# A change to a kernel

A Trainium2 kernel in Tile. Each change is traced through the code before it is run; then its result is given, and at the end why.

## The reference

~~~python
import math
import jax, jax.numpy as jnp
from jax import lax
import numpy as np
D_MODEL = 1024
BATCH = 1
SEQ = 2048
DEPTH = 1
N_META = 16
N_HEADS = 16
HEAD_DIM = 64
D_ATTN = N_HEADS * HEAD_DIM
D_CONV = D_MODEL
CONV_K = 31
Q_BLOCK = 128
LN_EPS = 1e-5
DEEPNORM_ALPHA = (2.0 * DEPTH) ** 0.25
DEEPNORM_BETA = (8.0 * DEPTH) ** -0.25
SPLITS = (D_ATTN, D_ATTN, D_ATTN,
          D_ATTN,
          D_CONV, D_CONV,
          D_CONV,
          D_MODEL, D_MODEL)
D_IN = sum(SPLITS)
kernel_name = "stickbreak_conformer_gated_hybrid"
def layer_norm(x, g, b):
    xf = x.astype(jnp.float32)
    mu = jnp.mean(xf, axis=-1, keepdims=True)
    var = jnp.mean(jnp.square(xf - mu), axis=-1, keepdims=True)
    return ((xf - mu) * lax.rsqrt(var + LN_EPS) * g.astype(jnp.float32)
            + b.astype(jnp.float32)).astype(x.dtype)
def stick_breaking_block(q_blk, k_pre, v_pre, q_start):
    nq, nk = q_blk.shape[2], k_pre.shape[2]
    z = jnp.einsum('bhqd,bhkd->bhqk', q_blk, k_pre).astype(jnp.float32) * (HEAD_DIM ** -0.5)
    q_pos = q_start + jnp.arange(nq)
    k_pos = jnp.arange(nk)
    mask = k_pos[None, :] < q_pos[:, None]
    log_beta = jax.nn.log_sigmoid(z)
    log_1m_beta = jnp.where(mask, log_beta - z, 0.0)
    csum = jnp.cumsum(log_1m_beta, axis=-1)
    suffix = csum[..., -1:] - csum
    attn = jnp.where(mask, jnp.exp(log_beta + suffix), 0.0)
    out = jnp.einsum('bhqk,bhkd->bhqd', attn, v_pre.astype(jnp.float32))
    return out.astype(q_blk.dtype)
def stick_breaking_attention(q, k, v):
    length = q.shape[2]
    bounds = [0, *range(N_META, length, Q_BLOCK), length]
    outs = []
    for lo, hi in zip(bounds[:-1], bounds[1:]):
        outs.append(stick_breaking_block(q[:, :, lo:hi], k[:, :, :hi], v[:, :, :hi], lo))
    return jnp.concatenate(outs, axis=2)
def causal_depthwise_conv(u, w, b):
    y = lax.conv_general_dilated(
        u, w[:, None, :].astype(u.dtype), window_strides=(1,), padding=[(CONV_K - 1, 0)],
        dimension_numbers=('NWC', 'WIO', 'NWC'), feature_group_count=u.shape[-1])
    return y + b
def hybrid_layer(x, w_in, dw_w, dw_b, conv_ln_g, conv_ln_b, w_attn_out, w_conv_out,
                 w_out, post_ln_g, post_ln_b):
    bsz, length, _ = x.shape
    proj = x @ w_in
    idx = np.cumsum(SPLITS)[:-1].tolist()
    q, k, v, z_a, u_c, g_c, z_c, gate_a, gate_c = jnp.split(proj, idx, axis=-1)
    def heads(t):
        return t.reshape(bsz, length, N_HEADS, HEAD_DIM).transpose(0, 2, 1, 3)
    o = stick_breaking_attention(heads(q), heads(k), heads(v))
    o = o.transpose(0, 2, 1, 3).reshape(bsz, length, D_ATTN)
    y_a = (o * jax.nn.silu(z_a)) @ w_attn_out
    u = u_c * jax.nn.sigmoid(g_c)
    c = causal_depthwise_conv(u, dw_w, dw_b)
    c = jax.nn.silu(layer_norm(c, conv_ln_g, conv_ln_b))
    y_c = (c * jax.nn.silu(z_c)) @ w_conv_out
    h = jax.nn.sigmoid(gate_a) * y_a + jax.nn.sigmoid(gate_c) * y_c
    out = h @ w_out
    return layer_norm(DEEPNORM_ALPHA * x + out, post_ln_g, post_ln_b)
def setup_inputs(seed: int = 0) -> dict:
    key = jax.random.key(seed)
    ks = jax.random.split(key, 16)
    f32 = jnp.float32
    x = jax.random.normal(ks[0], (BATCH, SEQ, D_MODEL), f32)
    meta_tokens = jax.random.normal(ks[1], (N_META, D_MODEL), f32)
    emb_ln_g = 1.0 + 0.02 * jax.random.normal(ks[2], (D_MODEL,), f32)
    emb_ln_b = 0.02 * jax.random.normal(ks[3], (D_MODEL,), f32)
    w_in = jax.random.normal(ks[4], (DEPTH, D_MODEL, D_IN), f32) * D_MODEL ** -0.5
    v_lo = 2 * D_ATTN
    col_scale = jnp.ones((D_IN,), f32).at[v_lo:v_lo + D_ATTN].set(DEEPNORM_BETA)
    w_in = w_in * col_scale
    dw_w = jax.random.normal(ks[5], (DEPTH, CONV_K, D_CONV), f32) * CONV_K ** -0.5
    dw_b = 0.02 * jax.random.normal(ks[6], (DEPTH, D_CONV), f32)
    conv_ln_g = 1.0 + 0.02 * jax.random.normal(ks[7], (DEPTH, D_CONV), f32)
    conv_ln_b = 0.02 * jax.random.normal(ks[8], (DEPTH, D_CONV), f32)
    w_attn_out = jax.random.normal(ks[9], (DEPTH, D_ATTN, D_MODEL), f32) * (D_ATTN ** -0.5 * DEEPNORM_BETA)
    w_conv_out = jax.random.normal(ks[10], (DEPTH, D_CONV, D_MODEL), f32) * (D_CONV ** -0.5 * DEEPNORM_BETA)
    w_out = jax.random.normal(ks[11], (DEPTH, D_MODEL, D_MODEL), f32) * (D_MODEL ** -0.5 * DEEPNORM_BETA)
    post_ln_g = 1.0 + 0.02 * jax.random.normal(ks[12], (DEPTH, D_MODEL), f32)
    post_ln_b = 0.02 * jax.random.normal(ks[13], (DEPTH, D_MODEL), f32)
    return {"x": x, "meta_tokens": meta_tokens, "emb_ln_g": emb_ln_g, "emb_ln_b": emb_ln_b,
            "w_in": w_in, "dw_w": dw_w, "dw_b": dw_b, "conv_ln_g": conv_ln_g,
            "conv_ln_b": conv_ln_b, "w_attn_out": w_attn_out, "w_conv_out": w_conv_out,
            "w_out": w_out, "post_ln_g": post_ln_g, "post_ln_b": post_ln_b}
def reference(x, meta_tokens, emb_ln_g, emb_ln_b, w_in, dw_w, dw_b, conv_ln_g, conv_ln_b,
              w_attn_out, w_conv_out, w_out, post_ln_g, post_ln_b):
    bsz = x.shape[0]
    meta = jnp.broadcast_to(meta_tokens.astype(x.dtype)[None], (bsz, N_META, x.shape[-1]))
    h = jnp.concatenate([meta, x], axis=1)
    h = layer_norm(h, emb_ln_g, emb_ln_b)
    for layer in range(DEPTH):
        h = hybrid_layer(h, w_in[layer], dw_w[layer], dw_b[layer], conv_ln_g[layer],
                         conv_ln_b[layer], w_attn_out[layer], w_conv_out[layer],
                         w_out[layer], post_ln_g[layer], post_ln_b[layer])
    return h[:, N_META:]
_first_inputs = setup_inputs
def setup_inputs(seed=0):
    import zlib
    import numpy as np
    out = dict(_first_inputs(seed))
    spreads = {}
    factors = {'meta_tokens': 8.0,
     'emb_ln_g': 2.777,
     'emb_ln_b': 2.991,
     'dw_b': 8.0,
     'conv_ln_g': 8.0,
     'conv_ln_b': 8.0,
     'post_ln_g': 2.891,
     'post_ln_b': 2.747}
    for name, (base, spread) in spreads.items():
        noise = np.random.default_rng([zlib.crc32(name.encode()), seed]).standard_normal(out[name].shape)
        drawn = base * np.exp(spread * noise) if base else spread * noise
        out[name] = __import__('jax').numpy.asarray(drawn.astype(out[name].dtype))
    for name, factor in factors.items():
        out[name] = (out[name] * factor).astype(out[name].dtype)
    return out
_narrow_inputs = setup_inputs
def setup_inputs(seed=0):
    out = dict(_narrow_inputs(seed))
    wider = {'conv_ln_g': 5.7, 'conv_ln_b': 5.87, 'post_ln_g': 3.25, 'post_ln_b': 3.25}
    for name, times in wider.items():
        mean = out[name].mean()
        out[name] = (mean + times * (out[name] - mean)).astype(out[name].dtype)
    return out
_drawn_inputs = setup_inputs
def setup_inputs(seed=0):
    import zlib
    import numpy as np
    out = dict(_drawn_inputs(seed))
    spreads = {}
    factors = {}
    for name, (base, spread) in spreads.items():
        noise = np.random.default_rng([zlib.crc32(name.encode()), seed]).standard_normal(out[name].shape)
        drawn = base * np.exp(spread * noise) if base else spread * noise
        out[name] = __import__('jax').numpy.asarray(drawn.astype(out[name].dtype))
    for name, factor in factors.items():
        out[name] = (out[name] * factor).astype(out[name].dtype)
    return out
~~~

## The kernel

This version passes the check below.

~~~python
from contextlib import ExitStack, contextmanager
import numpy as np
import concourse.bacc as bacc
import concourse.bass as bass
import concourse.tile as tile
from concourse import mybir
from concourse._compat import with_exitstack
from concourse.bass_utils import run_bass_kernel_spmd
from concourse.masks import make_identity
F32 = mybir.dt.float32
F32R = mybir.dt.float32r
AF = mybir.ActivationFunctionType
ALU = mybir.AluOpType
PSUM = bass.MemoryType.PSUM
DRAM = bass.MemoryType.DRAM
P = 128
D = 1024
KC = D // P
SEQ = 2048
META = 16
HALF = 1024
HD = 64
NPAIR = 8
TAPS = 31
EPS = 1e-5
ALPHA = 2.0 ** 0.25
HIGH = 4000
LOW = 4000
SCALE = HD ** -0.5
@with_exitstack
def tile_stickbreak_hybrid(ctx: ExitStack, tc: tile.TileContext, t, out: bass.AP):
    nc = tc.nc
    const = ctx.enter_context(tc.tile_pool(name="const", bufs=1))
    dram = ctx.enter_context(tc.tile_pool(name="dram", bufs=1, space=DRAM))
    wp = ctx.enter_context(tc.tile_pool(name="wp", bufs=2))
    xp = ctx.enter_context(tc.tile_pool(name="xp", bufs=1))
    sgp = ctx.enter_context(tc.tile_pool(name="sgp", bufs=2))
    psp = ctx.enter_context(tc.tile_pool(name="psp", bufs=2, space=PSUM))
    def bank(tag, bufs):
        return psp.tile([P, 512], F32, tag=tag, bufs=bufs, name="ps_" + tag)
    xn_d = dram.tile([SEQ, D], F32, name="xn_d")
    k_d = dram.tile([NPAIR, 2, P, META + HALF], F32R, name="k_d")
    v_d = dram.tile([META + SEQ, D], F32, name="v_d")
    og_d = dram.tile([D, SEQ], F32, name="og_d")
    c_d = dram.tile([D, SEQ], F32, name="c_d")
    zc_d = dram.tile([D, SEQ], F32, name="zc_d")
    ga_d = dram.tile([D, SEQ], F32, name="ga_d")
    gc_d = dram.tile([D, SEQ], F32, name="gc_d")
    h_d = dram.tile([D, SEQ], F32, name="h_d")
    ident = const.tile([P, P], F32, name="ident")
    make_identity(nc, ident)
    ones = const.tile([P, P], F32, name="ones")
    nc.vector.memset(ones, 1.0 / D)
    eps = const.tile([P, 1], F32, name="eps")
    nc.vector.memset(eps, EPS)
    dww = const.tile([P, KC, TAPS], F32, name="dww")
    vec = const.tile([P, 3, KC], F32, name="vec")
    tail = const.tile([P, KC, TAPS - 1], F32, name="tail")
    with tc.tile_pool(name="setup", bufs=1) as sp:
        rows = sp.tile([TAPS, D], F32, name="rows")
        nc.sync.dma_start(out=rows, in_=t["dw_w"][0])
        vrow = sp.tile([3 * KC, P], F32, name="vrow")
        for i, n in enumerate(("dw_b", "conv_ln_g", "conv_ln_b")):
            nc.sync.dma_start(out=vrow[i * KC:(i + 1) * KC, :],
                              in_=t[n].rearrange("o (k p) -> (o k) p", p=P))
        tp = bank("aT", 2)
        for k in range(KC):
            nc.tensor.transpose(tp[:, k * 32:k * 32 + TAPS], rows[:, k * P:(k + 1) * P], ident[0:TAPS, 0:TAPS])
        nc.vector.tensor_copy(dww, tp[:, 0:KC * 32].rearrange("p (k c) -> p k c", c=32)[:, :, 0:TAPS])
        tp = bank("aT", 2)
        nc.tensor.transpose(tp[:, 0:3 * KC], vrow, ident[0:3 * KC, 0:3 * KC])
        nc.vector.tensor_copy(vec, tp[:, 0:3 * KC].rearrange("p (a k) -> p a k", k=KC))
    @contextmanager
    def background():
        tc.cur_priority += LOW
        yield
        tc.cur_priority -= LOW
    def newton_rstd(pool, n, var, shape, eng=None):
        eng = eng or nc.vector
        ve = pool.tile(shape, F32, tag=n + "_v", name=n + "_v", bufs=1)
        nc.vector.tensor_scalar(ve, var, EPS, None, ALU.add)
        r = pool.tile(shape, F32, tag=n + "_r", name=n + "_r", bufs=1)
        nc.scalar.activation(r, ve, AF.Sqrt)
        nc.vector.reciprocal(r, r)
        q = pool.tile(shape, F32, tag=n + "_q", name=n + "_q", bufs=1)
        eng.tensor_tensor(q, r, r, ALU.mult)
        eng.tensor_tensor(q, q, ve, ALU.mult)
        nc.vector.tensor_scalar(q, q, -0.5, 1.5, ALU.mult, ALU.add)
        eng.tensor_tensor(r, r, q, ALU.mult)
        return r
    def row_stats(pool, xt, n):
        st = pool.tile([P, 2, 6], F32, tag="st", name="st", bufs=2)
        for g in range(2):
            nc.vector.bn_stats(st[0:n, g, :], xt[0:n, g * 512:(g + 1) * 512])
        mv = pool.tile([P, 2], F32, tag="mv", name="mv", bufs=2)
        nc.vector.bn_aggr(mv[0:n], st[0:n])
        ve = pool.tile([P, 1], F32, tag="rs_v", name="rs_v", bufs=2)
        nc.vector.tensor_scalar(ve[0:n], mv[0:n, 1:2], EPS, None, ALU.add)
        r = pool.tile([P, 1], F32, tag="rs_r", name="rs_r", bufs=2)
        nc.scalar.activation(r[0:n], ve[0:n], AF.Sqrt)
        nc.vector.reciprocal(r[0:n], r[0:n])
        q = pool.tile([P, 1], F32, tag="rs_q", name="rs_q", bufs=2)
        nc.vector.scalar_tensor_tensor(q[0:n], r[0:n], r[0:n], ve[0:n], ALU.mult, ALU.mult)
        nc.vector.tensor_scalar(q[0:n], q[0:n], -0.5, 1.5, ALU.mult, ALU.add)
        nc.vector.tensor_tensor(r[0:n], r[0:n], q[0:n], ALU.mult)
        return mv, r
    def bcast(pool, src, name):
        b = pool.tile([P, D], F32, tag=name, name=name, bufs=1)
        nc.sync.dma_start(out=b, in_=src.rearrange("(o d) -> o d", o=1).broadcast_to([P, D]))
        return b
    def split_w(src, shape=(KC, P)):
        raw = wp.tile([P, *shape], F32, tag="raw", name="raw")
        nc.sync.dma_start(out=raw, in_=src)
        wh = wp.tile([P, *shape], F32R, tag="wh", name="wh")
        nc.scalar.copy(wh, raw)
        wl = wp.tile([P, *shape], F32R, tag="wl", name="wl")
        nc.gpsimd.tensor_tensor(wl, raw, wh.bitcast(F32), ALU.subtract)
        return wh, wl
    w_in = t["w_in"][0].rearrange("(k p) c -> p k c", p=P)
    def w_chunk(seg, i):
        c = seg * D + i * P
        return split_w(w_in[:, :, c:c + P])
    def mm3(ps, w, xh, xl, c0, n, wk=lambda a, k: a[:, k, :]):
        wh, wl = w
        for k in range(KC):
            xhk, xlk = xh[:, k, c0:c0 + n], xl[:, k, c0:c0 + n]
            nc.tensor.matmul(ps, wk(wh, k), xhk, start=(k == 0), stop=False)
            nc.tensor.matmul(ps, wk(wh, k), xlk, start=False, stop=False)
            nc.tensor.matmul(ps, wk(wl, k), xhk, start=False, stop=(k == KC - 1))
    def alloc_x():
        xh = xp.tile([P, KC, META + HALF], F32R, tag="xh", name="xh")
        xl = xp.tile([P, KC, META + HALF], F32R, tag="xl", name="xl")
        return xh, xl
    def build_tile(pool, g, b, xh, xl, src, n, col, dst):
        xt = pool.tile([P, D], F32, tag="bx", name="bx", bufs=2)
        nc.sync.dma_start(out=xt[0:n], in_=src)
        mv, r = row_stats(pool, xt, n)
        xn = pool.tile([P, D], F32, tag="bn", name="bn", bufs=1)
        nc.vector.tensor_scalar(xn[0:n], xt[0:n], mv[0:n, 0:1], r[0:n], ALU.subtract, ALU.mult)
        nc.gpsimd.tensor_tensor(xn[0:n], xn[0:n], g[0:n], ALU.mult)
        nc.vector.tensor_tensor(xn[0:n], xn[0:n], b[0:n], ALU.add)
        if dst is not None:
            nc.sync.dma_start(out=dst, in_=xn[0:n])
        for q in range(2):
            tp = bank("aT", 2)
            for k in range(4):
                nc.tensor.transpose(tp[:, k * n:(k + 1) * n],
                                    xn[0:n, (4 * q + k) * P:(4 * q + k + 1) * P], ident[0:n, 0:n])
            tv = tp[:, 0:4 * n].rearrange("p (k c) -> p k c", c=n)
            hi = xh[:, 4 * q:4 * q + 4, col:col + n]
            nc.scalar.copy(hi, tv)
            nc.vector.tensor_tensor(xl[:, 4 * q:4 * q + 4, col:col + n], tv, hi.bitcast(F32), ALU.subtract)
    def build(pool, hf, xh, xl):
        g = bcast(pool, t["emb_ln_g"], "eg")
        b = bcast(pool, t["emb_ln_b"], "eb")
        off = META if hf == 0 else 0
        if hf == 0:
            build_tile(pool, g, b, xh, xl, t["meta_tokens"], META, 0, None)
        for i in range(HALF // P):
            r0 = hf * HALF + i * P
            build_tile(pool, g, b, xh, xl, t["x"][0, r0:r0 + P, :], P, off + i * P, xn_d[r0:r0 + P, :])
    def gate_evac(ps, i, c0, n, kind):
        sg = sgp.tile([P, 512], F32, tag="sg", name="sg")
        nc.scalar.activation(sg[:, 0:n], ps, AF.Sigmoid)
        if kind == "zc":
            nc.vector.tensor_tensor(sg[:, 0:n], ps, sg[:, 0:n], ALU.mult)
        dst = {"zc": zc_d, "ga": ga_d, "gc": gc_d}[kind]
        nc.sync.dma_start(out=dst[i * P:(i + 1) * P, c0:c0 + n], in_=sg[:, 0:n])
    SEG = {"zc": 6, "ga": 7, "gc": 8}
    def gates(hf, xh, xl, items, n=512):
        off = META if hf == 0 else 0
        for (kind, i) in items:
            w = w_chunk(SEG[kind], i)
            for c in range(0, HALF, n):
                ps = bank("mm", 2)[:, 0:n]
                mm3(ps, w, xh, xl, off + c, n)
                gate_evac(ps, i, hf * HALF + c, n, kind)
    def phase_a(hf, xh, xl, fillers):
        off = META if hf == 0 else 0
        ntok = HALF + off
        kchunks = [(0, 348), (348, 346), (694, 346)] if hf == 0 else [(0, 512), (512, 512)]
        kbase = 0 if hf == 0 else META + HALF
        nblk = 8 * (hf + 1)
        with tc.tile_pool(name=f"pa{hf}", bufs=1) as pa:
            d1 = pa.tile([P, 4 * 273], F32, name="d1")
            nc.gpsimd.memset(d1, 0.0)
            def proj_v(g):
                wv = w_in[:, :, 2 * D + g * 256:2 * D + (g + 1) * 256]
                w0 = split_w(wv[:, 0:4, :], (4, 256))
                w1 = split_w(wv[:, 4:8, :], (4, 256))
                tiles = ([(0, META, 0)] if hf == 0 else []) + [
                    (off + i * P, P, META + hf * HALF + i * P) for i in range(8)]
                for (c0, rows_, pos) in tiles:
                    ps = bank("mm", 2)[:, 0:256]
                    for k in range(KC):
                        wh, wl = (w0, w1)[k // 4]
                        a, b = xh[:, k, c0:c0 + P], xl[:, k, c0:c0 + P]
                        nc.tensor.matmul(ps, a, wh[:, k % 4, :], start=(k == 0), stop=False)
                        nc.tensor.matmul(ps, b, wh[:, k % 4, :], start=False, stop=False)
                        nc.tensor.matmul(ps, a, wl[:, k % 4, :], start=False, stop=(k == KC - 1))
                    vs = pa.tile([P, 256], F32, tag="vs", name="vs", bufs=3 - 2 * hf)
                    nc.scalar.copy(vs[0:rows_], ps[0:rows_])
                    nc.sync.dma_start(out=v_d[pos:pos + rows_, g * 256:(g + 1) * 256], in_=vs[0:rows_])
            def proj_k(p):
                w = w_chunk(1, p)
                ks = [pa.tile([P, META + HALF * (hf + 1)], F32R, tag=f"k{h}", name=f"k{h}", bufs=2) for h in range(2)]
                if hf == 1:
                    for h in range(2):
                        nc.gpsimd.dma_start(out=ks[h][:, 0:META + HALF], in_=k_d[p, h])
                for (c, n) in kchunks:
                    ps = bank("mm", 2)[:, 0:n]
                    mm3(ps, w, xh, xl, c, n)
                    for h in range(2):
                        a = slice(h * HD, (h + 1) * HD)
                        o = slice((1 - h) * HD, (2 - h) * HD)
                        dst = ks[h][:, kbase + c:kbase + c + n]
                        nc.scalar.copy(dst[a], ps[a])
                        nc.vector.tensor_tensor(dst[o], ps[a], dst[a].bitcast(F32), ALU.subtract)
                if hf == 0:
                    for h in range(2):
                        nc.sync.dma_start(out=k_d[p, h].bitcast(F32), in_=ks[h][:, 0:META + HALF].bitcast(F32))
                return ks
            def proj_q(p, ci):
                w = w_chunk(0, p)
                qs = [[pa.tile([P, 512], F32R, tag=f"q{h}{s}{ci}", name=f"q{h}{s}{ci}") for s in range(2)]
                      for h in range(2)]
                ps = bank("mm", 2)
                mm3(ps, w, xh, xl, off + ci * 512, 512)
                for h in range(2):
                    a = slice(h * HD, (h + 1) * HD)
                    o = slice((1 - h) * HD, (2 - h) * HD)
                    hi, lo = qs[h]
                    nc.scalar.copy(hi[a], ps[a])
                    nc.vector.tensor_tensor(lo[a], ps[a], hi[a].bitcast(F32), ALU.subtract)
                    nc.scalar.copy(hi[o], ps[a])
                    nc.vector.tensor_tensor(lo[o], ps[a], hi[a].bitcast(F32), ALU.subtract)
                return qs
            def proj_z(p):
                w = w_chunk(3, p)
                za = []
                for c in (0, 512):
                    ps = bank("mm", 2)
                    mm3(ps, w, xh, xl, off + c, 512)
                    sg = sgp.tile([P, 512], F32, tag="sg", name="sg")
                    nc.scalar.activation(sg, ps, AF.Sigmoid)
                    z = pa.tile([P, 512], F32, tag="za", name="za", bufs=3)
                    nc.vector.tensor_tensor(z, ps, sg, ALU.mult)
                    za.append(z)
                return za
            def load_v(p):
                vt = pa.tile([P, nblk, P], F32, tag="vt", name="vt", bufs=2)
                nc.sync.dma_start(
                    out=vt[:, 0:nblk, :],
                    in_=v_d[META:META + nblk * P, p * P:(p + 1) * P].rearrange("(b r) c -> r b c", r=P))
                vm = pa.tile([32, P], F32, tag="vm", name="vm", bufs=2)
                nc.gpsimd.memset(vm, 0.0)
                for h in range(2):
                    nc.sync.dma_start(out=vm[h * META:(h + 1) * META, h * HD:(h + 1) * HD],
                                      in_=v_d[0:META, p * P + h * HD:p * P + (h + 1) * HD])
                return vt, vm
            def attention(p, ci, ks, qs, vt, vm, za):
                for m in range(4 * hf + 2 * ci, 4 * hf + 2 * ci + 2):
                    o_ps = bank("o", 1)[:, 0:256]
                    prev = None
                    for j in range(m, -1, -1):
                        diag, low = j == m, j == 0
                        m0 = META if low else 0
                        nk = 256 + m0
                        ks0 = META + 256 * j - m0
                        f = pa.tile([P, 4 * 273], F32, tag="f", name="f", bufs=2)
                        b = pa.tile([P, 4 * 273], F32, tag="b", name="b", bufs=2)
                        f = f[:, 0:4 * (nk + 1)].rearrange("p (s c) -> p s c", s=4)
                        b = b[:, 0:4 * (nk + 1)].rearrange("p (s c) -> p s c", s=4)
                        for h in range(2):
                            z = None
                            for q in range(2):
                                if low or q == 0:
                                    z = bank("z", 3)
                                z0 = 0 if low else q * 256
                                tq = 2 * m + q - 8 * hf - 4 * ci
                                tk = slice(tq * P, (tq + 1) * P)
                                for s in range(2):
                                    nc.tensor.matmul(z[:, z0:z0 + nk], qs[h][s][:, tk], ks[h][:, ks0:ks0 + nk],
                                                     start=(s == 0), stop=(s == 1))
                                if low:
                                    nc.scalar.activation(f[:, 2 * h + q, 0:nk], z[:, 0:nk], AF.Sigmoid, scale=-SCALE)
                                    nc.scalar.activation(b[:, 2 * h + q, 0:nk], z[:, 0:nk], AF.Sigmoid, scale=SCALE)
                            if not low:
                                zv = z.rearrange("p (q c) -> p q c", q=2)
                                nc.scalar.activation(f[:, 2 * h:2 * h + 2, 0:nk], zv, AF.Sigmoid, scale=-SCALE)
                                nc.scalar.activation(b[:, 2 * h:2 * h + 2, 0:nk], zv, AF.Sigmoid, scale=SCALE)
                        nc.gpsimd.memset(f[:, :, nk:nk + 1], 0.0)
                        if diag:
                            for x, fill in ((f, 1.0), (b, 0.0)):
                                xv = x[:, :, m0:m0 + 256].rearrange("p (h q) c -> p h q c", h=2)
                                nc.gpsimd.affine_select(out=xv, in_=xv, pattern=[[0, 2], [P, 2], [-1, 256]],
                                                        compare_op=ALU.is_gt, fill=fill, base=0,
                                                        channel_multiplier=1)
                        dv = d1[:, 0:4 * (nk + 1)].rearrange("p (s c) -> p s c", s=4)
                        if diag:
                            nc.vector.memset(dv[:, :, nk:nk + 1], 1.0)
                        else:
                            if low:
                                nc.vector.memset(d1[:, 0:4 * 257].rearrange("p (s c) -> p s c", s=4)[:, :, 256:257], 0.0)
                            nc.vector.tensor_copy(dv[:, :, nk:nk + 1], prev[:, :, 0:1])
                        ff = f.rearrange("p s c -> p (s c)")[:, ::-1]
                        dd = d1[:, 0:4 * (nk + 1)][:, ::-1]
                        nc.vector.tensor_tensor_scan(ff, ff, dd, 0.0, ALU.mult, ALU.add)
                        if low:
                            nc.vector.memset(dv[:, :, nk:nk + 1], 0.0)
                        nc.vector.tensor_tensor(b[:, :, m0:nk], b[:, :, m0:nk], f[:, :, m0 + 1:nk + 1], ALU.mult)
                        if low:
                            am = pa.tile([P, 2, 32], F32, tag="am", name="am", bufs=2)
                            nc.vector.tensor_tensor(
                                am.rearrange("p q (h c) -> p h q c", h=2),
                                b[:, :, 0:META].rearrange("p (h q) c -> p h q c", h=2),
                                f[:, :, 1:META + 1].rearrange("p (h q) c -> p h q c", h=2), ALU.mult)
                        prev = f
                        aT = []
                        for h in range(2):
                            tp = bank("aT", 2)
                            for blk in range(2):
                                for q in range(2):
                                    if diag and blk > q:
                                        continue
                                    c = m0 + blk * P
                                    nc.tensor.transpose(tp[:, (2 * blk + q) * P:(2 * blk + q + 1) * P],
                                                        b[:, 2 * h + q, c:c + P], ident)
                            a = pa.tile([P, 512], F32, tag="at", name="at", bufs=4 - hf)
                            if diag:
                                nc.scalar.copy(a[:, 0:256], tp[:, 0:256])
                                nc.scalar.copy(a[:, 384:512], tp[:, 384:512])
                            else:
                                nc.scalar.copy(a, tp)
                            aT.append(a)
                        for blk in range(2):
                            q0 = P if diag and blk else 0
                            for h in range(2):
                                hs = slice(h * HD, (h + 1) * HD)
                                nc.tensor.matmul(o_ps[hs, q0:256], vt[:, 2 * j + blk, hs],
                                                 aT[h][:, blk * 256 + q0:(blk + 1) * 256],
                                                 start=(diag and blk == 0), stop=False)
                        if low:
                            tp = bank("aT", 2)
                            for q in range(2):
                                nc.tensor.transpose(tp[0:32, q * P:(q + 1) * P], am[:, q, :], ident)
                            a = pa.tile([32, 256], F32, tag="atm", name="atm", bufs=1)
                            nc.scalar.copy(a, tp[0:32, 0:256])
                            nc.tensor.matmul(o_ps, vm, a, start=False, stop=True)
                    g0 = (m % 2) * 256
                    og = pa.tile([P, 256], F32, tag="og", name="og", bufs=2)
                    nc.vector.tensor_tensor(og, o_ps, za[ci][:, g0:g0 + 256], ALU.mult)
                    nc.sync.dma_start(out=og_d[p * P:(p + 1) * P, m * 256:(m + 1) * 256], in_=og)
            def conv(i):
                wg = w_chunk(5, i)
                wu = w_chunk(4, i)
                u = pa.tile([P, TAPS - 1 + HALF], F32, tag="u", name="u", bufs=2 - hf)
                pad = TAPS - 1 - off
                if hf == 0:
                    nc.gpsimd.memset(u[:, 0:pad], 0.0)
                else:
                    nc.gpsimd.tensor_copy(u[:, 0:pad], tail[:, i, :])
                for (c, n) in kchunks:
                    ps = bank("mm", 2)[:, 0:n]
                    mm3(ps, wg, xh, xl, c, n)
                    sg = sgp.tile([P, 512], F32, tag="sg", name="sg")
                    nc.scalar.activation(sg[:, 0:n], ps, AF.Sigmoid)
                    ps = bank("mm", 2)[:, 0:n]
                    mm3(ps, wu, xh, xl, c, n)
                    nc.vector.tensor_tensor(u[:, pad + c:pad + c + n], ps, sg[:, 0:n], ALU.mult)
                if hf == 0:
                    nc.gpsimd.tensor_copy(tail[:, i, :], u[:, HALF:HALF + TAPS - 1])
                acc = pa.tile([P, HALF], F32, tag="acc", name="acc", bufs=2 - hf)
                with background():
                    nc.vector.tensor_scalar(acc, u[:, 0:HALF], dww[:, i, 0:1], vec[:, 0, i:i + 1],
                                            ALU.mult, ALU.add)
                    for k in range(1, TAPS):
                        nc.vector.scalar_tensor_tensor(acc, u[:, k:k + HALF], dww[:, i, k:k + 1], acc,
                                                       ALU.mult, ALU.add)
                    nc.sync.dma_start(out=c_d[i * P:(i + 1) * P, hf * HALF:(hf + 1) * HALF], in_=acc)
            print("free A", tc_free(tc))
            def prep(p):
                if p % 2 == 0:
                    proj_v(p // 2)
                ks = proj_k(p)
                vt, vm = load_v(p)
                za = proj_z(p)
                return ks, vt, vm, za
            cur = prep(0)
            qs = [proj_q(0, 0), proj_q(0, 1)]
            for p in range(NPAIR):
                more = p + 1 < NPAIR
                ks, vt, vm, za = cur
                with tc.high_priority(HIGH):
                    attention(p, 0, ks, qs[0], vt, vm, za)
                    attention(p, 1, ks, qs[1], vt, vm, za)
                if more:
                    cur = prep(p + 1)
                    q0 = proj_q(p + 1, 0)
                conv(p)
                gates(hf, xh, xl, fillers.get(p, []))
                if more:
                    qs = [q0, proj_q(p + 1, 1)]
    def phase_b(hf, nxt, between):
        with tc.tile_pool(name=f"pb{hf}", bufs=1) as pb:
            def small(tag, bufs=2):
                return pb.tile([P, 512], F32, tag=tag, name=tag, bufs=bufs)
            def cols(s):
                return slice(hf * HALF + s * 512, hf * HALF + (s + 1) * 512)
            def conv_norm(s):
                cs = cols(s)
                d = [small(f"d{i}", 1) for i in range(KC)]
                for i in range(KC):
                    nc.sync.dma_start(out=d[i], in_=c_d[i * P:(i + 1) * P, cs])
                acc = small("cs", 1)
                nc.vector.tensor_tensor(acc, d[0], d[1], ALU.add)
                for i in range(2, KC):
                    nc.vector.tensor_tensor(acc, acc, d[i], ALU.add)
                mu = bank("z", 3)
                nc.tensor.matmul(mu, ones, acc, start=True, stop=True)
                acc = small("cs", 1)
                for i in range(KC):
                    nc.vector.tensor_tensor(d[i], d[i], mu, ALU.subtract)
                    if i == 0:
                        nc.scalar.activation(acc, d[i], AF.Square)
                    else:
                        sq = small("sq")
                        nc.scalar.activation(sq, d[i], AF.Square)
                        nc.gpsimd.tensor_tensor(acc, acc, sq, ALU.add)
                var = bank("z", 3)
                nc.tensor.matmul(var, ones, acc, start=True, stop=True)
                ve = small("sq")
                nc.vector.tensor_scalar(ve, var, EPS, None, ALU.add)
                r = small("r", 1)
                nc.scalar.activation(r, ve, AF.Sqrt)
                nc.vector.reciprocal(r, r)
                q = small("sq")
                nc.vector.tensor_tensor(q, r, r, ALU.mult)
                nc.vector.tensor_tensor(q, q, ve, ALU.mult)
                nc.vector.tensor_scalar(q, q, -0.5, 1.5, ALU.mult, ALU.add)
                nc.vector.tensor_tensor(r, r, q, ALU.mult)
                for i in range(KC):
                    zc = small("zc")
                    nc.sync.dma_start(out=zc, in_=zc_d[i * P:(i + 1) * P, cs])
                    nc.vector.tensor_tensor(d[i], d[i], r, ALU.mult)
                    nc.vector.tensor_scalar(d[i], d[i], vec[:, 1, i:i + 1], vec[:, 2, i:i + 1], ALU.mult, ALU.add)
                    nc.gpsimd.tensor_tensor(zc, zc, d[i], ALU.mult)
                    sg = small("sq")
                    nc.scalar.activation(sg, d[i], AF.Sigmoid)
                    nc.vector.tensor_tensor(d[i], zc, sg, ALU.mult)
                return d
            def split_act(srcs=None, s=0):
                hi = [pb.tile([P, 512], F32R, tag=f"ah{k}", name=f"ah{k}") for k in range(KC)]
                lo = [pb.tile([P, 512], F32R, tag=f"al{k}", name=f"al{k}") for k in range(KC)]
                for k in range(KC):
                    if srcs is None:
                        src = small("or")
                        nc.sync.dma_start(out=src, in_=og_d[k * P:(k + 1) * P, cols(s)])
                    else:
                        src = srcs[k]
                    nc.scalar.copy(hi[k], src)
                    nc.vector.tensor_tensor(lo[k], src, hi[k].bitcast(F32), ALU.subtract)
                return hi, lo
            def branch(s, wsrc, gate_d, hi, lo, h, first):
                cs = cols(s)
                wv = wsrc[0].rearrange("(k p) c -> p k c", p=P)
                for j in range(KC):
                    wh, wl = split_w(wv[:, :, j * P:(j + 1) * P])
                    gt = small("gt")
                    nc.sync.dma_start(out=gt, in_=gate_d[j * P:(j + 1) * P, cs])
                    ps = bank("mm", 2)
                    for k in range(KC):
                        nc.tensor.matmul(ps, wh[:, k, :], hi[k], start=(k == 0), stop=False)
                        nc.tensor.matmul(ps, wh[:, k, :], lo[k], start=False, stop=False)
                        nc.tensor.matmul(ps, wl[:, k, :], hi[k], start=False, stop=(k == KC - 1))
                    if first:
                        nc.vector.tensor_tensor(h[j], ps, gt, ALU.mult)
                    else:
                        nc.vector.tensor_tensor(gt, ps, gt, ALU.mult)
                        nc.gpsimd.tensor_tensor(h[j], h[j], gt, ALU.add)
                        nc.sync.dma_start(out=h_d[j * P:(j + 1) * P, cs], in_=h[j])
            print("free B", tc_free(tc))
            d = conv_norm(0)
            between()
            for s in range(2):
                with tc.high_priority(100):
                    hi, lo = split_act(d)
                if s == 0:
                    d = conv_norm(1)
                h = [small(f"h{j}", 1) for j in range(KC)]
                branch(s, t["w_conv_out"], gc_d, hi, lo, h, True)
                hi, lo = split_act(None, s)
                branch(s, t["w_attn_out"], ga_d, hi, lo, h, False)
                if s == 0 and nxt is not None:
                    build(pb, hf + 1, *nxt())
    def load_wout():
        wh, wl = alloc_x()
        wo = t["w_out"][0]
        for k in range(KC):
            hi, lo = wh[:, k, 0:D], wl[:, k, 0:D]
            raw = wp.tile([P, D], F32, tag="raw", name="raw")
            nc.sync.dma_start(out=raw, in_=wo[k * P:(k + 1) * P, :])
            nc.scalar.copy(hi, raw)
            nc.vector.tensor_tensor(lo, raw, hi.bitcast(F32), ALU.subtract)
        return wh, wl
    def phase_c(hp, wh, wl):
        hv = h_d.rearrange("(k p) c -> p k c", p=P)
        with tc.tile_pool(name="pc", bufs=2) as pc:
            pg = bcast(pc, t["post_ln_g"][0], "pg")
            pbias = bcast(pc, t["post_ln_b"][0], "pbias")
            for g in range(SEQ // P):
                r0 = g * P
                raw = hp.tile([P, KC, P], F32, tag="hr", name="hr")
                nc.sync.dma_start(out=raw, in_=hv[:, :, r0:r0 + P])
                hi = hp.tile([P, KC, P], F32R, tag="hh", name="hh")
                nc.scalar.copy(hi, raw)
                lo = hp.tile([P, KC, P], F32R, tag="hl", name="hl")
                nc.vector.tensor_tensor(lo, raw, hi.bitcast(F32), ALU.subtract)
                xn = pc.tile([P, D], F32, tag="xn", name="xn", bufs=3)
                nc.sync.dma_start(out=xn, in_=xn_d[r0:r0 + P, :])
                y = pc.tile([P, D], F32, tag="y", name="y")
                for e in range(2):
                    ps = bank("z", 3) if e == 0 else bank("aT", 2)
                    es = slice(e * 512, (e + 1) * 512)
                    for k in range(KC):
                        a, b = hi[:, k, :], lo[:, k, :]
                        nc.tensor.matmul(ps, a, wh[:, k, es], start=(k == 0), stop=False)
                        nc.tensor.matmul(ps, b, wh[:, k, es], start=False, stop=False)
                        nc.tensor.matmul(ps, a, wl[:, k, es], start=False, stop=(k == KC - 1))
                    nc.vector.scalar_tensor_tensor(y[:, es], xn[:, es], ALPHA, ps, ALU.mult, ALU.add)
                mv, r = row_stats(pc, y, P)
                o = pc.tile([P, D], F32, tag="ot", name="ot")
                nc.vector.tensor_scalar(o, y, mv[:, 0:1], r, ALU.subtract, ALU.mult)
                eng = nc.vector if g == SEQ // P - 1 else nc.gpsimd
                eng.tensor_tensor(o, o, pg, ALU.mult)
                nc.vector.tensor_tensor(o, o, pbias, ALU.add)
                nc.sync.dma_start(out=out[0, r0:r0 + P, :], in_=o)
    nxt_x = []
    def alloc_x_next():
        nxt_x.append(alloc_x())
        return nxt_x[0]
    allg = [(k, i) for k in ("zc", "ga", "gc") for i in range(KC)]
    x0 = alloc_x()
    with tc.tile_pool(name="bld", bufs=1) as bp:
        build(bp, 0, *x0)
        gates(0, *x0, allg[0:8])
    phase_a(0, *x0, {})
    phase_b(0, alloc_x_next, lambda: gates(0, *x0, allg[8:24]))
    x1 = nxt_x[0]
    gates(1, *x1, allg[0:2])
    phase_a(1, *x1, {p: allg[2 + p:3 + p] for p in range(6)})
    hp = ctx.enter_context(tc.tile_pool(name="hp", bufs=2))
    wo = []
    def before_b1():
        gates(1, *x1, allg[8:24])
        wo.append(load_wout())
    phase_b(1, None, before_b1)
    phase_c(hp, *wo[0])
def tc_free(tc):
    from concourse.tile import free_sbuf_bytes_per_partition as g
    return g(tc)
def kernel(**inputs):
    names = ["x", "meta_tokens", "emb_ln_g", "emb_ln_b", "w_in", "dw_w", "dw_b", "conv_ln_g", "conv_ln_b",
             "w_attn_out", "w_conv_out", "w_out", "post_ln_g", "post_ln_b"]
    arrays = [np.ascontiguousarray(np.asarray(inputs[n])) for n in names]
    nc = bacc.Bacc("TRN2", target_bir_lowering=False, num_devices=1)
    aps = {n: nc.dram_tensor(n, a.shape, mybir.dt.from_np(a.dtype), kind="ExternalInput").ap()
           for n, a in zip(names, arrays)}
    out = nc.dram_tensor("out", (1, SEQ, D), F32, kind="ExternalOutput").ap()
    with tile.TileContext(nc, schedule_with_timeline_sim=True) as tc:
        tile_stickbreak_hybrid(tc, aps, out)
    res = run_bass_kernel_spmd(nc, [dict(zip(names, arrays))], core_ids=[0])
    return res.results[0]["out"]
~~~

## The check

Each version is built for the chip and then run in the instruction-level simulator with its race detector on. The run must end, and the outputs must be finite and agree with the reference within bounds. A version can fail by a data race, a semaphore race, a deadlock, NaN or inf, wrong values, a read of memory that it has not written, or a refusal by the build. The simulator fills memory that was never written with NaN and refuses most reads of bytes that still belong to an earlier tile. Tile gives a tile its slot at its first write; tiles of one tag take their slots in the order in which the code first writes them, while other ready work may be reordered; a deadlock over slots is found when the kernel is built. The race detector takes semaphore waits and drains, with what follows from them, as order. Queue order serves between TensorE's matmuls and transposes, except in the row-tile case below; on another engine it does not order a compute instruction's write after an earlier compute instruction's read, whatever the distance. It also counts as data races, when nothing orders them, two engines on one PSUM bank and 32-partition quadrant, reads included; two matmuls from different row tiles of one tiling mode into one bank and quadrant; and two Pool instructions in which different Q7 cores both read or both write the same 16 partitions, the cores being counted from each operand's start partition. A wait on an engine's compute instruction covers its earlier compute instructions. Most reads of SBUF or PSUM bytes last written under another tensor's name are refused, padding included.

## Change 1, to the kernel above

~~~diff
--- before.py
+++ after.py
@@ -56,20 +56,6 @@
     dww = const.tile([P, KC, TAPS], F32, name="dww")
     vec = const.tile([P, 3, KC], F32, name="vec")
     tail = const.tile([P, KC, TAPS - 1], F32, name="tail")
-    with tc.tile_pool(name="setup", bufs=1) as sp:
-        rows = sp.tile([TAPS, D], F32, name="rows")
-        nc.sync.dma_start(out=rows, in_=t["dw_w"][0])
-        vrow = sp.tile([3 * KC, P], F32, name="vrow")
-        for i, n in enumerate(("dw_b", "conv_ln_g", "conv_ln_b")):
-            nc.sync.dma_start(out=vrow[i * KC:(i + 1) * KC, :],
-                              in_=t[n].rearrange("o (k p) -> (o k) p", p=P))
-        tp = bank("aT", 2)
-        for k in range(KC):
-            nc.tensor.transpose(tp[:, k * 32:k * 32 + TAPS], rows[:, k * P:(k + 1) * P], ident[0:TAPS, 0:TAPS])
-        nc.vector.tensor_copy(dww, tp[:, 0:KC * 32].rearrange("p (k c) -> p k c", c=32)[:, :, 0:TAPS])
-        tp = bank("aT", 2)
-        nc.tensor.transpose(tp[:, 0:3 * KC], vrow, ident[0:3 * KC, 0:3 * KC])
-        nc.vector.tensor_copy(vec, tp[:, 0:3 * KC].rearrange("p (a k) -> p a k", k=KC))
     @contextmanager
     def background():
         tc.cur_priority += LOW
@@ -104,22 +90,27 @@
         nc.vector.tensor_scalar(q[0:n], q[0:n], -0.5, 1.5, ALU.mult, ALU.add)
         nc.vector.tensor_tensor(r[0:n], r[0:n], q[0:n], ALU.mult)
         return mv, r
+    def norm_apply(dst, src, mv, r, g, b, n=P, cols=slice(0, D)):
+        nc.vector.scalar_tensor_tensor(dst[0:n, cols], src[0:n, cols], mv[0:n, 0:1], g[0:n, cols],
+                                       ALU.subtract, ALU.mult)
+        nc.vector.scalar_tensor_tensor(dst[0:n, cols], dst[0:n, cols], r[0:n], b[0:n, cols],
+                                       ALU.mult, ALU.add)
     def bcast(pool, src, name):
         b = pool.tile([P, D], F32, tag=name, name=name, bufs=1)
         nc.sync.dma_start(out=b, in_=src.rearrange("(o d) -> o d", o=1).broadcast_to([P, D]))
         return b
-    def split_w(src, shape=(KC, P)):
+    def split_w(src, shape=(KC, P), pool=None, bufs=2):
         raw = wp.tile([P, *shape], F32, tag="raw", name="raw")
         nc.sync.dma_start(out=raw, in_=src)
-        wh = wp.tile([P, *shape], F32R, tag="wh", name="wh")
+        wh = (pool or wp).tile([P, *shape], F32R, tag="wh", name="wh", bufs=bufs)
         nc.scalar.copy(wh, raw)
-        wl = wp.tile([P, *shape], F32R, tag="wl", name="wl")
+        wl = (pool or wp).tile([P, *shape], F32R, tag="wl", name="wl", bufs=bufs)
         nc.gpsimd.tensor_tensor(wl, raw, wh.bitcast(F32), ALU.subtract)
         return wh, wl
     w_in = t["w_in"][0].rearrange("(k p) c -> p k c", p=P)
-    def w_chunk(seg, i):
+    def w_chunk(seg, i, **kw):
         c = seg * D + i * P
-        return split_w(w_in[:, :, c:c + P])
+        return split_w(w_in[:, :, c:c + P], **kw)
     def mm3(ps, w, xh, xl, c0, n, wk=lambda a, k: a[:, k, :]):
         wh, wl = w
         for k in range(KC):
@@ -127,18 +118,31 @@
             nc.tensor.matmul(ps, wk(wh, k), xhk, start=(k == 0), stop=False)
             nc.tensor.matmul(ps, wk(wh, k), xlk, start=False, stop=False)
             nc.tensor.matmul(ps, wk(wl, k), xhk, start=False, stop=(k == KC - 1))
+    def setup():
+        with tc.tile_pool(name="setup", bufs=1) as sp:
+            rows = sp.tile([TAPS, D], F32, name="rows")
+            nc.sync.dma_start(out=rows, in_=t["dw_w"][0])
+            vrow = sp.tile([3 * KC, P], F32, name="vrow")
+            for i, n in enumerate(("dw_b", "conv_ln_g", "conv_ln_b")):
+                nc.sync.dma_start(out=vrow[i * KC:(i + 1) * KC, :],
+                                  in_=t[n].rearrange("o (k p) -> (o k) p", p=P))
+            tp = bank("aT", 2)
+            for k in range(KC):
+                nc.tensor.transpose(tp[:, k * 32:k * 32 + TAPS], rows[:, k * P:(k + 1) * P], ident[0:TAPS, 0:TAPS])
+            nc.vector.tensor_copy(dww, tp[:, 0:KC * 32].rearrange("p (k c) -> p k c", c=32)[:, :, 0:TAPS])
+            tp = bank("aT", 2)
+            nc.tensor.transpose(tp[:, 0:3 * KC], vrow, ident[0:3 * KC, 0:3 * KC])
+            nc.vector.tensor_copy(vec, tp[:, 0:3 * KC].rearrange("p (a k) -> p a k", k=KC))
     def alloc_x():
         xh = xp.tile([P, KC, META + HALF], F32R, tag="xh", name="xh")
         xl = xp.tile([P, KC, META + HALF], F32R, tag="xl", name="xl")
         return xh, xl
-    def build_tile(pool, g, b, xh, xl, src, n, col, dst):
-        xt = pool.tile([P, D], F32, tag="bx", name="bx", bufs=2)
+    def build_tile(pool, g, b, xh, xl, src, n, col, dst, xbufs):
+        xt = pool.tile([P, D], F32, tag="bx", name="bx", bufs=xbufs)
         nc.sync.dma_start(out=xt[0:n], in_=src)
         mv, r = row_stats(pool, xt, n)
-        xn = pool.tile([P, D], F32, tag="bn", name="bn", bufs=1)
-        nc.vector.tensor_scalar(xn[0:n], xt[0:n], mv[0:n, 0:1], r[0:n], ALU.subtract, ALU.mult)
-        nc.gpsimd.tensor_tensor(xn[0:n], xn[0:n], g[0:n], ALU.mult)
-        nc.vector.tensor_tensor(xn[0:n], xn[0:n], b[0:n], ALU.add)
+        xn = xt
+        norm_apply(xn, xt, mv, r, g, b, n)
         if dst is not None:
             nc.sync.dma_start(out=dst, in_=xn[0:n])
         for q in range(2):
@@ -150,15 +154,15 @@
             hi = xh[:, 4 * q:4 * q + 4, col:col + n]
             nc.scalar.copy(hi, tv)
             nc.vector.tensor_tensor(xl[:, 4 * q:4 * q + 4, col:col + n], tv, hi.bitcast(F32), ALU.subtract)
-    def build(pool, hf, xh, xl):
+    def build(pool, hf, xh, xl, xbufs=3):
         g = bcast(pool, t["emb_ln_g"], "eg")
         b = bcast(pool, t["emb_ln_b"], "eb")
         off = META if hf == 0 else 0
-        if hf == 0:
-            build_tile(pool, g, b, xh, xl, t["meta_tokens"], META, 0, None)
         for i in range(HALF // P):
             r0 = hf * HALF + i * P
-            build_tile(pool, g, b, xh, xl, t["x"][0, r0:r0 + P, :], P, off + i * P, xn_d[r0:r0 + P, :])
+            build_tile(pool, g, b, xh, xl, t["x"][0, r0:r0 + P, :], P, off + i * P, xn_d[r0:r0 + P, :], xbufs)
+        if hf == 0:
+            build_tile(pool, g, b, xh, xl, t["meta_tokens"], META, 0, None, xbufs)
     def gate_evac(ps, i, c0, n, kind):
         sg = sgp.tile([P, 512], F32, tag="sg", name="sg")
         nc.scalar.activation(sg[:, 0:n], ps, AF.Sigmoid)
@@ -175,6 +179,13 @@
                 ps = bank("mm", 2)[:, 0:n]
                 mm3(ps, w, xh, xl, off + c, n)
                 gate_evac(ps, i, hf * HALF + c, n, kind)
+    def first_gates(pool, xh, xl, items, n=256):
+        ws = [w_chunk(SEG[kind], i, pool=pool, bufs=len(items)) for kind, i in items]
+        for c in range(0, HALF, n):
+            for (kind, i), w in zip(items, ws):
+                ps = bank("mm", 2)[:, 0:n]
+                mm3(ps, w, xh, xl, META + c, n)
+                gate_evac(ps, i, c, n, kind)
     def phase_a(hf, xh, xl, fillers):
         off = META if hf == 0 else 0
         ntok = HALF + off
@@ -378,7 +389,6 @@
                         nc.vector.scalar_tensor_tensor(acc, u[:, k:k + HALF], dww[:, i, k:k + 1], acc,
                                                        ALU.mult, ALU.add)
                     nc.sync.dma_start(out=c_d[i * P:(i + 1) * P, hf * HALF:(hf + 1) * HALF], in_=acc)
-            print("free A", tc_free(tc))
             def prep(p):
                 if p % 2 == 0:
                     proj_v(p // 2)
@@ -479,7 +489,6 @@
                         nc.vector.tensor_tensor(gt, ps, gt, ALU.mult)
                         nc.gpsimd.tensor_tensor(h[j], h[j], gt, ALU.add)
                         nc.sync.dma_start(out=h_d[j * P:(j + 1) * P, cs], in_=h[j])
-            print("free B", tc_free(tc))
             d = conv_norm(0)
             between()
             for s in range(2):
@@ -505,6 +514,7 @@
         return wh, wl
     def phase_c(hp, wh, wl):
         hv = h_d.rearrange("(k p) c -> p k c", p=P)
+        banks = [("z", 3), ("aT", 2), ("z", 3), ("aT", 2), ("z", 3), ("o", 1), ("mm", 2), ("mm", 2)]
         with tc.tile_pool(name="pc", bufs=2) as pc:
             pg = bcast(pc, t["post_ln_g"][0], "pg")
             pbias = bcast(pc, t["post_ln_b"][0], "pbias")
@@ -520,7 +530,7 @@
                 nc.sync.dma_start(out=xn, in_=xn_d[r0:r0 + P, :])
                 y = pc.tile([P, D], F32, tag="y", name="y")
                 for e in range(2):
-                    ps = bank("z", 3) if e == 0 else bank("aT", 2)
+                    ps = bank(*banks[(2 * g + e) % 8])
                     es = slice(e * 512, (e + 1) * 512)
                     for k in range(KC):
                         a, b = hi[:, k, :], lo[:, k, :]
@@ -530,22 +540,24 @@
                     nc.vector.scalar_tensor_tensor(y[:, es], xn[:, es], ALPHA, ps, ALU.mult, ALU.add)
                 mv, r = row_stats(pc, y, P)
                 o = pc.tile([P, D], F32, tag="ot", name="ot")
-                nc.vector.tensor_scalar(o, y, mv[:, 0:1], r, ALU.subtract, ALU.mult)
-                eng = nc.vector if g == SEQ // P - 1 else nc.gpsimd
-                eng.tensor_tensor(o, o, pg, ALU.mult)
-                nc.vector.tensor_tensor(o, o, pbias, ALU.add)
-                nc.sync.dma_start(out=out[0, r0:r0 + P, :], in_=o)
+                for e in range(2):
+                    cs = slice(e * 512, (e + 1) * 512)
+                    norm_apply(o, y, mv, r, pg, pbias, P, cs)
+                    nc.sync.dma_start(out=out[0, r0:r0 + P, cs], in_=o[:, cs])
     nxt_x = []
     def alloc_x_next():
         nxt_x.append(alloc_x())
         return nxt_x[0]
     allg = [(k, i) for k in ("zc", "ga", "gc") for i in range(KC)]
     x0 = alloc_x()
+    order0 = [g for g in allg if g[0] != "zc"] + allg[0:8]
+    NF = 6
     with tc.tile_pool(name="bld", bufs=1) as bp:
-        build(bp, 0, *x0)
-        gates(0, *x0, allg[0:8])
+        build(bp, 0, *x0, xbufs=4)
+        first_gates(bp, *x0, order0[0:NF])
+        setup()
     phase_a(0, *x0, {})
-    phase_b(0, alloc_x_next, lambda: gates(0, *x0, allg[8:24]))
+    phase_b(0, alloc_x_next, lambda: gates(0, *x0, order0[NF:24]))
     x1 = nxt_x[0]
     gates(1, *x1, allg[0:2])
     phase_a(1, *x1, {p: allg[2 + p:3 + p] for p in range(6)})
@@ -556,9 +568,6 @@
         wo.append(load_wout())
     phase_b(1, None, before_b1)
     phase_c(hp, *wo[0])
-def tc_free(tc):
-    from concourse.tile import free_sbuf_bytes_per_partition as g
-    return g(tc)
 def kernel(**inputs):
     names = ["x", "meta_tokens", "emb_ln_g", "emb_ln_b", "w_in", "dw_w", "dw_b", "conv_ln_g", "conv_ln_b",
              "w_attn_out", "w_conv_out", "w_out", "post_ln_g", "post_ln_b"]
~~~

### Trace

1. Diff, in order.
 - The setup block (pool `setup`, `rows`, `vrow`, two `aT` banks, writes of `dww` and `vec`) leaves the top.
 - `norm_apply` is new: two DVE ops on `[0:n, cols]`.
 - `split_w` and `w_chunk` gain `pool` and `bufs` for tags `wh` and `wl`.
 - `setup()` returns as a function.
 - `build_tile` drops tag `bn`, normalises in place in `bx`, and takes `xbufs`. `build` puts the meta tile last.
 - `first_gates` is new: all weights first, then chunks of 256 columns.
 - Both prints and `tc_free` go.
 - `phase_c` rotates through eight banks, uses `norm_apply` and stores in halves.
 - Driver: `order0` puts `ga` and `gc` before `zc`, `NF = 6`, `xbufs=4`, `setup()` comes after `first_gates`, and `between` takes `order0[NF:24]`.

2. Setup move. `dww` and `vec` are first read in `conv(0)` (`dww[:, i, 0:1]`, `vec[:, 0, i:i + 1]`), inside `phase_a(0, ...)`. `setup()` is called before that, and it writes all of `dww` (8x31) and `vec` (3x8) under those names. `ident` is still written at the top. `tail` is still written in half 0's conv. The nested pool `setup` closes inside `bld`, in stack order. Closed.

3. `norm_apply` arithmetic. The first op gives (x - mean) * g, the second gives that * r + b. This equals ((x - mean) * r) * g + b up to rounding. Operands: `src`, `g`, `dst` and `b` are SBUF tiles starting at partition 0, with `mv[0:n, 0:1]` and `r[0:n]` as [n,1] fp32 scalars, also at partition 0. The Trainium skill on the Vector engine warns of two SBUF inputs starting in different quadrants; here all start in quadrant 0. In place, `xn = xt`: each element is read and written at the same address. The second op reads what the first wrote on the same engine, and Tile tracks that RAW and adds the wait. Closed.

4. `bx` slots. Half 0: nine tiles over four slots (eight of x, then meta). Meta fills rows 0:16 only, and all its reads are `[0:n]` with n = 16. The x tile releases its slot after the `xn_d` store and the transposes. In `phase_b(0)`, `xbufs` defaults to 3: 3 x 4 KiB, against 2 `bx` + 1 `bn` before. Same bytes.

5. Meta last. Does anything read columns 0:16 of `xh` before the write? `first_gates` reads `META + c`, from column 16 on. `proj_v` reads `c0 = 0`, but comes after `build`. Closed.

6. `first_gates` slots. There are six weight pairs in `bld` with `bufs=6`: each first write has its own slot, so no wait on matmuls. `raw` has two slots in `wp`, released by the ACT copy and the Pool subtraction, neither of which depends on a later tile. Loops: c = 0, 256, 512, 768, six items each, 24 `mm` banks over two slots, each released by `gate_evac`. The kind is `ga` for all six, so the evac is just Sigmoid and a store. `n=256` with `sg[:, 0:n]` is consistent. No cycle.

7. Space at `bld`: `eg` + `eb` 8 KiB, `bx` 16, `wh`/`wl` 48, small stats under 1, `setup` 4.5, `xp` 65 (2 x 8 x 1040 x 4 = 66,560 B), `wp` `raw` + `wh` + `wl` 24, `sgp` 4, const about 3. Sum about 174 KiB, far from about 208. Closed.

8. `phase_c` banks. Indices (2g+e) % 8: g=0 gives z, aT; g=1 z, aT; g=2 z, o; g=3 mm, mm; g=4 wraps. The buf counts 3, 2, 1, 2 match those used elsewhere, eight banks in all. Each bank is a full `[P, 512]` with `start=(k == 0)`, and its reader is one DVE op. The halves of `o` are each written in full before their store; `r` and `mv` are used within the iteration. Closed.

9. Driver, gate order. `allg` = zc 0..7, ga 0..7, gc 0..7. `order0` = ga 0..7, gc 0..7, zc 0..7. `first_gates` takes `order0[0:6]` = ga 0..5. `phase_a(0, *x0, {})` has empty fillers, so no gate is written there. `order0[6:24]` = ga 6, 7, gc 0..7, zc 0..7, all run by `between()`. Total 24, each once.
 Where are they first read? `ga_d` and `gc_d` for half 0 are read in `branch`, after `between()`. Fine.

10. `zc_d` is different. Does a read precede the write? In `phase_b`: `d = conv_norm(0)` and only then `between()`. Inside `conv_norm(0)`, `nc.sync.dma_start(out=zc, in_=zc_d[i * P:(i + 1) * P, cs])` runs for i = 0..7 with cs = 0:512. The sole writer is `gate_evac`, with `dst = {"zc": zc_d, ...}[kind]`. Before this point only kind `ga` has been evacuated (step 9), so no byte of `zc_d` has been written. In the old driver `gates(0, *x0, allg[0:8])` had written zc 0..7 for columns 0:1024 before phase A.
 Can Tile move the write ahead? Dependencies follow the traced order: the later write of `zc_d[0:128, 0:512]` is a WAR behind this read, not a producer for it. So the read meets unwritten DRAM on every schedule.
 Middle trip: i = 4 reads rows 512:640, also unwritten. Last, i = 7: same. `conv_norm(1)` comes after `between()` and is served. Half 1: zc 0, 1 by `gates(1, *x1, allg[0:2])`, and zc 2..7 by the fillers p = 0..5, before `phase_b(1)`. Only half 0's first 512 tokens are hit.

11. Form of the failure. `zc_d` is a pool tile in DRAM, and its first access here is a read. Either the read of an unwritten tile is refused, or the DMA's read meets the NaN fill. The printed lines do not decide the builder's response. The primary fault in each is a read of never-written memory.

12. Weighing. Steps 2 to 8 close: the setup move, in-place norm, slot counts, space and bank rotation hold. Step 10 is certain on every schedule and is the only fault. The forecast is a failure by a read of `zc_d` before anything has written it, with NaN as a less likely label for the same fault.

Verdict before the run: it reads memory that it has not written, or goes out of bounds (chance of passing: 2 in 100).

### Result

The version produced NaN or inf.

~~~text
NonfiniteError: zc_d_77 has 65536 nan elements, 100%
~~~

## Trying a fix

Step 10 found this fault: the message's `zc_d_77` is the DRAM tile `zc_d`, and its 65536 NaN elements are one read of 128 rows by 512 columns in `conv_norm(0)`. A repair must write half 0's eight `zc` chunks before `phase_b(0)`; the empty filler slots of `phase_a(0)` leave `ga`/`gc` first.

~~~diff
--- before.py
+++ after.py
@@ -557,6 +557,6 @@
         first_gates(bp, *x0, order0[0:NF])
         setup()
-    phase_a(0, *x0, {})
-    phase_b(0, alloc_x_next, lambda: gates(0, *x0, order0[NF:24]))
+    phase_a(0, *x0, {p: order0[16 + p:17 + p] for p in range(KC)})
+    phase_b(0, alloc_x_next, lambda: gates(0, *x0, order0[NF:16]))
     x1 = nxt_x[0]
     gates(1, *x1, allg[0:2])
~~~

The fillers write zc 0..7 over columns 0:1024 before `conv_norm(0)` is traced, so its reads depend on real stores. `order0[NF:16]` leaves ga 6, 7 and gc 0..7, so 6 + 8 + 10 = 24 chunks, each once. The fillers allocate only from `wp`, `sgp` and `mm`, as half 1's do, so no space is added. The remaining risk is a second fault in the bank rotation, the in-place norm or slot order that the NaN hid. Chance of passing: 90 in 100.

The patched version passed the check.

The run confirms that writing `zc` 0 to 7 from the fillers of `phase_a(0)` removes the fault; the patched version was not run on a chip. It is a cure. `between()` keeps 10 of its 18 items. "must write half 0's eight `zc` chunks before `phase_b(0)`" is too strong: only columns 0:512 must precede `conv_norm(0)`. Moving `d = conv_norm(0)` behind `between()` would also serve.

## Why change 1 failed

The deciding rule is the check's: the simulator fills memory that was never written with NaN, and a dependency follows the traced order, so a later write cannot serve an earlier read. Before the change, `gates(0, *x0, allg[0:8])` ahead of phase A protected the load. A chip would be harmed too (not run): by the code the load precedes every `zc` write, so leftover DRAM bytes would gate the first 512 tokens.

The trace in hindsight. The forecast was right in cause: step 10 decided it. The result appeared as NaN, which step 11 had named as one form and step 12 had ranked as a less likely label. Recounted in the failing version: 24 gate items, 18 of them in `between()`; 24 `mm` banks in `first_gates`; 66,560 B for `xp`; about 174 KiB at `bld`; the eight-bank rotation. All agree with the code.

Step 11 left two forms open. The result settles that this version built and its read met the NaN fill. The patched version keeps the changes closed in steps 2 to 8, and its pass shows that the NaN hid no second fault that the check finds.

To carry over. When a driver reorders the items that fill DRAM scratch tensors, list for each tensor its readers in traced order, including any that runs before a callback such as `between()`, and confirm that every block each one reads has been written by then.
